# A change to a kernel

A Trainium2 kernel in raw Bass. Each change is traced through the code before it is run; then its result is given, and at the end why.

## The inputs

From the reference program:

~~~python
D_MODEL = 1024
BATCH = 1
SEQ = 512
DEPTH = 2
HEAD_DIM = 64
N_EVEN = (DEPTH + 1) // 2
N_ODD = DEPTH // 2
NORM_EPS = 1e-6
D_FF = ((8 * D_MODEL // 3 + 255) // 256) * 256
POOL_WINDOWS = (2, 4, 8, 16)
POOL_GROUPS = len(POOL_WINDOWS)
POOL_WIDTH = D_MODEL // 4
POOL_GC = POOL_WIDTH // POOL_GROUPS
ATTN_Q_HEADS = (3 * D_MODEL // 4) // HEAD_DIM
ATTN_KV_HEADS = ATTN_Q_HEADS // 3
GQA_GROUP = ATTN_Q_HEADS // ATTN_KV_HEADS
WINDOW = 128
ATTN_BLOCK = 128
ROPE_THETA = 10000.0
EVEN_IN = POOL_WIDTH + (ATTN_Q_HEADS + 2 * ATTN_KV_HEADS) * HEAD_DIM
EVEN_MIX = POOL_WIDTH + ATTN_Q_HEADS * HEAD_DIM
CONV_CH = D_MODEL // 2
CONV_K = 31
SSM_INNER = D_MODEL
SSM_HEAD_DIM = 64
SSM_HEADS = SSM_INNER // SSM_HEAD_DIM
SSM_GROUPS = 4
SSM_STATE = 128
SSM_CONV = 4
SSM_CHUNK = 128
SSM_XBC = SSM_INNER + 2 * SSM_GROUPS * SSM_STATE
ODD_IN = 2 * CONV_CH + SSM_INNER + SSM_XBC + 2 * SSM_HEADS
ODD_MIX = CONV_CH + SSM_INNER
GRID_W = 64
Q_BLOCK = 128
EPS = 1e-6
def setup_inputs(seed=0):
    out = dict(first_inputs(seed))
    for name, value in second_inputs(seed + 1).items():
        if name != "x":
            out[name + "_2"] = value
    return out
def setup_inputs(seed=0):
    import zlib
    import numpy as np
    out = dict(_drawn_inputs(seed))
    spreads = {}
    factors = {'ev_sink': 8.0,
     'cv_ln_b': 4.383,
     'ssm_conv_b': 2.782,
     'q_norm_g_2': 7.412,
     'k_norm_g_2': 7.501,
     'q_a_norm_g_2': 5.779}
    for name, (base, spread) in spreads.items():
        noise = np.random.default_rng([zlib.crc32(name.encode()), seed]).standard_normal(out[name].shape)
        drawn = base * np.exp(spread * noise) if base else spread * noise
        out[name] = jnp.asarray(drawn.astype(out[name].dtype))
    for name, factor in factors.items():
        out[name] = (out[name] * factor).astype(out[name].dtype)
    return out
~~~

## The kernel

This version passes the check below. Parts that the changes do not touch are left out, as marked.

~~~python
from contextlib import ExitStack
import concourse.bass as bass
import numpy as np
from concourse import mybir
P = 128
S = 512
D = 1024
KD = D // P
F = 2816
NF = F // P
EPS = 1e-6
RING = 4
AHEAD = 3
OPEN = 3
DOWN = (8, 8, 6)
ACCS = 4
STAT, SPREAD = 4, 5
SCORES, TURNED, HEADS = 4, 6, 7
F2 = 4096
NH = F2 // 2 // P
HD = 64
NEG = -1e30
POOL_W, Q_HEADS, KV_HEADS = 256, 12, 4
EVEN_PAIRS = [(0, 3), (1, 4), (2, 5), (6, 9), (7, 10), (8, 11)]
EVEN_ORDER = [("lin", 0), ("lin", 1), ("lin", 2), ("lin", 3), ("grp", 0), ("grp", 1), ("rot", 2)]
# ... lines 26 to 30 left out
SH, SG, SN = 16, 4, 128
ODD_LINS = 2 * CONV_T + 16 + 1 + 8
LOG_TERMS = 7
QR, KR = 3, 2
RAWS = 5
QK = 96
# ... lines 37 to 40 left out
class Counts:
    def __init__(self):
        self.blocks = 0
        self.tiles = 0
        self.hidden = 0
        self.sums = 0
        self.squares = 0
        self.norms = 0
        self.xr = 0
        self.xn = 0
        self.units = 0
        self.heads = 0
        self.marks = {}
    def at(self, name):
        return self.marks.get(name, 0)
    def copy(self):
        k = Counts()
        k.blocks, k.tiles, k.hidden, k.sums, k.squares = self.blocks, self.tiles, self.hidden, self.sums, self.squares
        k.norms, k.xr, k.xn, k.units, k.heads = self.norms, self.xr, self.xn, self.units, self.heads
        k.marks = dict(self.marks)
        return k
    def add(self, name, n):
        self.marks[name] = self.at(name) + n
# ... lines 64 to 72 left out
def build(nc, t, stop=99):
    with ExitStack() as ctx:
# ... lines 75 to 84 left out
        xh = sb("xh", [P, KD, S], F32R)
        xl = sb("xl", [P, KD, S], F32R)
# ... lines 87 to 90 left out
        meancol = sb("meancol", [P, 6])
        gains = sb("gains", [P, 20, KD])
        stat = sb("stat", [P, 2, 48])
        red = sb("red", [P, 3, 8])
        sq = sb("sq", [P, 2, S])
        sqsum = sb("sqsum", [P, S])
# ... lines 97 to 103 left out
        e_tab, e_wg, e_small, e_nsink, e_pw, e_u, e_a, e_qk, e_v, m_hi, m_lo = over(
# ... lines 105 to 122 left out
        b_tab, b_small, c_hi, c_lo, b_qk, b_va, krot, _, b_q, b_k, b_vb = over(
# ... lines 124 to 132 left out
        bank = [ctx.enter_context(nc.psum_tensor(f"bank{i}", [P, S], F32)) for i in range(8)]
# ... lines 134 to 136 left out
        w_rounded, w_rest = sem("w_rounded"), sem("w_rest")
        blocks_done, acc_drained = sem("blocks_done"), sem("acc_drained")
        silu_done, hh_done, hl_done = sem("silu_done"), sem("hh_done"), sem("hl_done")
        y_squared, sum_used = sem("y_squared"), sem("sum_used")
# ... lines 141 to 150 left out
        pooled, pool_rounded, pool_split = sem("pooled"), sem("pool_rounded"), sem("pool_split")
        scores_ready, rowmax_ready, probs_ready = sem("scores_ready"), sem("rowmax_ready"), sem("probs_ready")
        probs_scaled, probs_turned, turned_copied = sem("probs_scaled"), sem("probs_turned"), sem("turned_copied")
        attended, head_rounded, head_split = sem("attended"), sem("head_rounded"), sem("head_split")
# ... lines 155 to 167 left out
        def rest_done(g):
            return RING + g + 1
        def slot_free(g):
            return g + 1
        def block_done(g):
            return RING + g + 1
        def acc_free(n):
            return n + 1
        def drained(n):
            return ACCS + n + 1
# ... lines 178 to 193 left out
        def products(pe, out, slot, hi, lo, first, last):
            for k in range(len(hi)):
                wh, wl = w_hi[:, slot, k * P:(k + 1) * P], w_lo[:, slot, k * P:(k + 1) * P]
                pe.matmul(out, wh, hi[k], start=first and k == 0, stop=False)
                pe.matmul(out, wh, lo[k], start=False, stop=False)
                mm = pe.matmul(out, wl, hi[k], start=False, stop=last and k == len(hi) - 1)
            mm.then_inc(blocks_done, 1)
        def sum_squares(pe, src, first, mean=0, to=STAT):
            for n in range(4):
                mm = pe.matmul(bank[to][:, n:n + 1], src[:, n * P:(n + 1) * P], meancol[:, mean:mean + 1],
                               start=first and n == 0, stop=True, skip_group_check=True)
            mm.then_inc(squares_summed, 1)
        def spread(pe, c, to=SPREAD):
            pe.wait_ge(rstd_ready, c.norms + 1)
            for n in range(4):
                mm = pe.matmul(bank[to][:, n * P:(n + 1) * P], stat[:, 1, n:n + 1].to_broadcast([P, P]),
                               ident[:], start=True, stop=True)
            mm.then_inc(spread_ready, 1)
        def std(act, c, n, source=STAT):
            act.wait_ge(squares_summed, c.squares + n)
            act.activation(stat[:, 0, 0:4], bank[source][:, 0:4], ACT.Sqrt, bias=EPS).then_inc(std_ready, 1)
        def rstd(dve, c):
            dve.wait_ge(std_ready, c.at("std") + 1)
            dve.reciprocal(stat[:, 1, 0:4], stat[:, 0, 0:4]).then_inc(rstd_ready, 1)
            dve.wait_ge(spread_ready, c.norms + 1)
# ... lines 219 to 233 stand in the diff
            def scaled(k):
                if k >= 2:
# ... lines 236 to 289 left out
        def part(pe, out, slot, k, hi, lo, first, last):
            wh, wl = w_hi[:, slot, k * P:(k + 1) * P], w_lo[:, slot, k * P:(k + 1) * P]
            pe.matmul(out, wh, hi, start=first, stop=False)
            pe.matmul(out, wh, lo, start=False, stop=False)
            return pe.matmul(out, wl, hi, start=False, stop=last)
        def pre_pe(pe, c):
            B, T = c.blocks, c.tiles
            for j in range(OPEN):
                pe.wait_ge(acc_drained, acc_free(T + j))
            pe.wait_ge(w_rest, rest_done(B + OPEN - 1))
            for k in range(KD):
                pe.wait_ge(xl_ready, c.xn + k + 1)
                for j in range(OPEN):
                    mm = part(pe, bank[(T + j) % ACCS][:], (B + j) % RING, k, xh[:, k, :], xl[:, k, :], k == 0, k == KD - 1)
                    if k == KD - 1:
                        mm.then_inc(blocks_done, 1)
            pe.wait_ge(squares_added, c.at("added") + KD - 1)
# ... lines 307 to 315 stand in the diff
            c.add("sq", KD)
            c.add("added", KD - 1)
            c.squares += 1
            c.xn += KD
        def norm_pe(pe, c):
            pe.wait_ge(squares_added, c.at("added") + KD - 1)
            sum_squares(pe, sqsum, True)
            spread(pe, c)
        def norm_act(act, c, src, ready):
# ... lines 325 to 327 left out
            std(act, c, 1)
# ... lines 329 to 331 left out
        def norm_dve(dve, c, src, gain):
# ... lines 333 to 340 left out
            for k in range(KD):
# ... lines 342 to 344 left out
                dve.tensor_tensor(xl[:, k, :], tmp[:, k % 2, :], xh[:, k, :].bitcast(F32), ALU.subtract)\
                   .then_inc(xl_ready, 1)
            dve.wait_ge(xl_ready, c.xn + KD)
        def norm_end(c):
# ... lines 349 to 364 stand in the diff
                for j in range(4):
                    load(sp, it * 4 + (B + j), (B + j) % RING, t["ffn_up"][i, it * 4 + j])
            B += 2 * NF
            with sp.Fori(0, 2) as it:
                for m in range(4):
                    for b, nk in enumerate(DOWN):
                        j = 3 * m + b
                        load(sp, it * 12 + (B + j), (B + j) % RING,
                             t["ffn_down"][i, it * 4 + m][:, b * 1024:b * 1024 + nk * P])
        def ffn_pool(pool, c, i):
            B = c.blocks
            with pool.Fori(1, NF // 2) as it:
                for j in range(4):
                    rest_block(pool, it * 4 + (B + j), (B + j) % RING, 1024)
            B += 2 * NF
# ... lines 380 to 382 left out
        def ffn_pe(pe, c, i):
            B, T = c.blocks, c.tiles
            with pe.Fori(1, NF // 2) as it:
                for j in range(4):
                    pe.wait_ge(acc_drained, it * 4 + acc_free(T + j))
                    pe.wait_ge(w_rest, it * 4 + rest_done(B + j))
                    products(pe, bank[(T + j) % ACCS][:], (B + j) % RING,
# ... lines 390 to 402 stand in the diff
        def ffn_act(act, c, i):
            B, T, H = c.blocks, c.tiles, c.hidden
            def two(it, first):
                for n in range(2):
# ... lines 407 to 410 left out
                    act.wait_ge(acc_drained, it * 4 + drained(T + 2 * n))
# ... lines 412 to 415 left out
            with act.Fori(1, NF // 2) as it:
                two(it, False)
            c.tiles += 2 * NF
            for m in range(KD):
                for b in range(3):
                    round_ahead(act, B + 2 * NF + 3 * m + b)
                y_act(act, c, m, y)
            c.tiles -= 2 * NF
        def ffn_dve(dve, ch, c, i):
            B, T, H = c.blocks, c.tiles, c.hidden
            with dve.Fori(0, NF // 2) as it:
                for n in range(2):
                    dve.wait_ge(blocks_done, it * 4 + block_done(B + 2 * n))
                    dve.wait_ge(hl_done, it * 2 + (H + n + 1))
                    dve.tensor_tensor(sig[:, n, :], bank[(T + 2 * n) % ACCS][:], factor, ALU.mult)\
                       .then_inc(acc_drained, 1)
                    dve.wait_ge(blocks_done, it * 4 + block_done(B + 2 * n + 1))
                    dve.tensor_tensor(h[:, n, :], bank[(T + 2 * n + 1) % ACCS][:], factor, ALU.mult)\
                       .then_inc(acc_drained, 1)
                    dve.wait_ge(silu_done, it * 2 + (c.at("h") + n + 1))
                    dve.wait_ge(acc_drained, it * 4 + drained(T + 2 * n + 1))
                    dve.tensor_tensor(h[:, n, :], h[:, n, :], sig[:, n, :], ALU.mult).then_inc(h_ready, 1)
                    dve.wait_ge(hh_done, it * 2 + (H + n + 1))
                    dve.tensor_tensor(hl[:, it * 2 + n, :], h[:, n, :], hh[:, it * 2 + n, :].bitcast(F32),
                                      ALU.subtract).then_inc(hl_done, 1)
            c.tiles += 2 * NF
            y_begin(dve, ch)
            for m in range(KD):
                y_dve(dve, c, m, B + 2 * NF + 3 * m + 2)
                y_sum(dve, c, m)
            c.tiles -= 2 * NF
        def ffn_end(c):
            c.blocks += 2 * NF + 3 * KD
# ... lines 449 to 455 stand in the diff
                    for j in range(RING):
                        load(sp, it * RING + (g + j), (g + j) % RING, arr[it * RING + j])
# ... lines 458 to 466 left out
        def xs_of(hi, lo, n, first=0):
            return [hi[:, first + k, :] for k in range(n)], [lo[:, first + k, :] for k in range(n)]
# ... lines 469 to 473 left out
        def project(pe, c, tile, parts):
            pe.wait_ge(acc_drained, acc_free(tile))
            for b, (hi, lo) in enumerate(parts):
                products(pe, bank[tile % ACCS][:], take_block(pe, c), hi, lo, b == 0, b == len(parts) - 1)
        def project_values(pe, c, tile):
            pe.wait_ge(acc_drained, acc_free(tile))
            slot = take_block(pe, c)
            for n in range(4):
                out, tok = bank[tile % ACCS][:, n * P:(n + 1) * P], slice(n * P, (n + 1) * P)
                for k in range(KD):
# ... lines 484 to 486 left out
                    mm = pe.matmul(out, xl[:, k, tok], wh, start=False, stop=k == KD - 1)
            mm.then_inc(blocks_done, 1)
# ... lines 489 to 491 left out
        def y_begin(dve, ch):
            ch.link(dve.memset(sqsum[:], 0.0))
        def out_pe(pe, c, parts):
            for m in range(KD):
                project(pe, c, c.tiles + m, parts)
        def out_act(act, c, nblk, g0, y, done=0):
            for m in range(KD):
                for b in range(nblk):
                    if nblk * m + b >= done:
                        round_ahead(act, g0 + nblk * m + b)
                y_act(act, c, m, y)
        def out_dve(dve, ch, c, nblk, g0, y):
            y_begin(dve, ch)
            for m in range(KD):
                dve.wait_ge(blocks_done, block_done(g0 + nblk * m + nblk - 1))
                dve.tensor_copy(y[:, m, :], bank[(c.tiles + m) % ACCS][:]).then_inc(acc_drained, 1)
# ... lines 508 to 517 stand in the diff
                        pe.wait_ge(probs_ready, g - 1)
                    pe.matmul(bank[SCORES + g % 2][:, 0:u["keys"]], u["q"], u["k"], start=True, stop=True)\
                      .then_inc(scores_ready, 1)
                if 0 <= s - 2 < n:
                    u, g = units[s - 2], c.units + s - 2
                    pe.wait_ge(probs_scaled, g + 1)
                    if g:
                        pe.wait_ge(turned_copied, g)
                    for j in range(len(u["v"])):
                        mm = pe.transpose(bank[TURNED][:, j * P:(j + 1) * P], pbuf[:, g % 3, j * P:(j + 1) * P],
                                          ident[:])
                    mm.then_inc(probs_turned, 1)
                if 0 <= s - 3 < n:
                    u, g = units[s - 3], c.units + s - 3
                    pe.wait_ge(turned_copied, g + 1)
                    hd = c.heads + (s - 3) // 4
                    if (s - 3) % 4 == 0 and hd >= 2:
                        pe.wait_ge(head_split, hd - 1)
                    for j, v in enumerate(u["v"]):
# ... lines 537 to 546 stand in the diff
                    dve.wait_ge(scores_ready, g + 1)
                    if g >= 3:
                        dve.wait_ge(probs_turned, g - 2)
# ... lines 550 to 560 stand in the diff
                    dve.wait_ge(probs_ready, g + 1)
                    if u["mask"] is not None:
                        ch.link(dve.tensor_tensor(r[:, 4:5], r[:, 2:3], r[:, 3:4], ALU.add))
                        ch.link(dve.reciprocal(r[:, 5:6], r[:, 4:5]))
                    else:
# ... lines 566 to 577 stand in the diff
                    u, g = units[s], c.units + s
                    r = red[:, g % 3, :]
# ... lines 580 to 590 stand in the diff
                    if g >= 2:
                        act.wait_ge(attended, g - 1)
                    act.activation(ptb[:, g % 2, 0:u["keys"]], bank[TURNED][:, 0:u["keys"]], ACT.Copy)\
                       .then_inc(turned_copied, 1)
                if s - 4 >= 0 and (s - 4) % 4 == 3 and s - 4 < n:
                    u, g = units[s - 4], c.units + s - 4
                    act.wait_ge(attended, g + 1)
                    act.activation(u["hi"], bank[HEADS][u["half"], :], ACT.Copy).then_inc(head_rounded, 1)
        def attend_end(c, units):
            c.units += len(units)
            c.heads += len(units) // 4
        NB = S // P
        def even_units():
            units = []
            for j, pair in enumerate(EVEN_PAIRS):
                for side, head in enumerate(pair):
                    half = slice(side * HD, (side + 1) * HD)
                    keys = head // 3 // 2
                    for n in range(NB):
                        lo, hi = max(n - 1, 0), min(n + 1, NB - 1)
                        width = (hi - lo + 1) * P
# ... lines 612 to 618 stand in the diff
            return units
        def even_sp(sp, c):
            stream_sp(sp, c.blocks, t["ev_in"], 12)
# ... lines 622 to 625 left out
        def even_end(c):
            c.blocks += 20
            c.tiles += len(EVEN_ORDER)
# ... lines 629 to 633 left out
        def even_pe(pe, c):
            k = Counts()
            k.blocks = c.blocks + OPEN + 1
            for n, (kind, i) in list(enumerate(EVEN_ORDER))[OPEN + 1:]:
# ... lines 638 to 643 left out
                elif kind == "rot":
# ... lines 645 to 647 left out
                    pe.matmul(out, e_tab[:, 2432:2560], raw[:, i % 2, :], start=True, stop=True).then_inc(side_done, 1)
# ... lines 649 to 651 left out
                    pe.wait_ge(tables_loaded, 48)
                    pe.matmul(out, e_wg[:, i, :], e_pw[:, i, :], start=True, stop=True).then_inc(side_done, 1)
# ... lines 654 to 664 stand in the diff
            act.dma_start(e_wg[:], t["ev_wg"]).then_inc(tables_loaded, 16)
            act.dma_start(e_small[:], t["ev_small"]).then_inc(tables_loaded, 16)
            g = c.blocks
            for n, (kind, i) in enumerate(EVEN_ORDER):
# ... lines 669 to 672 left out
                if kind == "lin" and i >= 2:
                    act.wait_ge(blocks_done, block_done(g - 1))
                    act.activation(raw[:, i % 2, :], bank[(c.tiles + n) % ACCS][:], ACT.Copy).then_inc(raw_copied, 1)
# ... lines 676 to 684 stand in the diff
            ch.link(dve.memset(e_u[:], 0.0))
            ch.link(dve.tensor_scalar(e_nsink[:], e_small[:, 2:14], -1.0, None, ALU.mult))
            for q in range(2):
                ch.link(dve.tensor_tensor(e_tab[:, q * S:(q + 1) * S], e_tab[:, q * S:(q + 1) * S], factor, ALU.mult))
            side = c.at("side")
            for n, (kind, i) in enumerate(EVEN_ORDER):
                src = bank[(c.tiles + n) % ACCS][:]
                if kind == "lin" and i < 2:
                    dve.wait_ge(blocks_done, block_done(c.blocks + i))
                    dve.tensor_tensor(e_u[:, i, 8:8 + S], src, factor, ALU.mult).then_inc(acc_drained, 1)
                    dve.wait_ge(acc_drained, drained(c.tiles + n))
# ... lines 696 to 709 left out
                elif kind == "rot":
# ... lines 711 to 714 left out
                    dve.tensor_tensor(tmp[:, i % 2, :], src, e_tab[:, S:2 * S], ALU.mult).then_inc(acc_drained, 1)
                    dve.wait_ge(acc_drained, drained(c.tiles + n))
                    dve.tensor_tensor(e_qk[:, i - 2, :], e_qk[:, i - 2, :], tmp[:, i % 2, :], ALU.add)\
                       .then_inc(rotated, 1)
                elif kind == "grp":
# ... lines 720 to 723 left out
                    dve.tensor_tensor(m_lo[:, i, :], tmp[:, i, :], m_hi[:, i, :].bitcast(F32), ALU.subtract)\
                       .then_inc(pool_split, 1)
                    dve.wait_ge(pool_split, i + 1)
                else:
                    dve.wait_ge(blocks_done, block_done(c.blocks + 10 + i))
# ... lines 729 to 737 stand in the diff
        LAST = 2 * CONV_T + 25
        PRODUCTS_AT = 0
        LN_AT = 48
        def odd_sp(sp, c):
            stream_sp(sp, c.blocks, t["od_in"], ODD_LINS)
            g = c.blocks + ODD_LINS
            for m in range(KD):
                for b, nk in enumerate((8, 4)):
                    n = 2 * m + b
                    load(sp, g + n, (g + n) % RING, t["od_out"][m][:, b * 1024:b * 1024 + nk * P])
# ... lines 748 to 795 left out
        def odd_pe(pe, c):
# ... lines 797 to 803 left out
            for n in range(4):
                tok = slice(n * P, (n + 1) * P)
                pe.transpose(bank[T % ACCS][:, n * 32:(n + 1) * 32], work[0:32, 2, tok], ident[0:32, 0:32])
                mm = pe.transpose(bank[T % ACCS][:, P + n * 32:P + (n + 1) * 32], o_r[:, tok], ident[0:32, 0:32])
            mm.then_inc(side_done, 1)
            def turn(j):
                pe.wait_ge(acc_drained, acc_free(T + 1 + j))
                pe.wait_ge(xbc_done, 16)
                n, half = j // 2, j % 2
                for q in range(4):
                    mm = pe.transpose(bank[(T + 1 + j) % ACCS][:, q * P:(q + 1) * P],
# ... lines 815 to 821 left out
            for s in range(n + 2):
# ... lines 823 to 844 left out
                if s < n:
                    head, st = units[s]
                    if s >= 2:
                        pe.wait_ge(exps_ready, s - 1)
                    for d, (lo, hi, mask) in enumerate(((st * P, S, o_mask[:, 0, :]), (0, (st + 1) * P, o_mask[:, 1, :]))):
# ... lines 850 to 853 left out
                        mm = pe.matmul(out[:, st * P:(st + 1) * P], identb[:], mask, start=False, stop=True,
                                       skip_group_check=True)
                    mm.then_inc(decays_spread, 1)
                if 0 <= s - 2 < n:
                    head, st = units[s - 2]
                    half, pair = slice(head % 2 * HD, (head % 2 + 1) * HD), head // 2
# ... lines 860 to 872 left out
            B, T = c.blocks + ODD_LINS, T + 9
# ... lines 874 to 893 left out
        def odd_act(act, c):
# ... lines 895 to 899 left out
            B, T = c.blocks, c.tiles
# ... lines 901 to 968 left out
        def odd_dve(dve, ch, c):
            B, T = c.blocks, c.tiles
# ... lines 971 to 1069 left out
            def scale_in(j):
                n, half = j // 2, j % 2
# ... lines 1072 to 1083 left out
            for s in range(n + 3):
# ... lines 1085 to 1106 left out
                if s < n:
                    head, st = units[s]
# ... lines 1109 to 1137 left out
        SIDES2 = ([("spread", i) for i in range(RAWS)] + [("spread", RAWS), ("spread", RAWS + 1), ("rotkr", 0)]
# ... lines 1139 to 1143 left out
        ORDER2 = LINS2 + SIDES2 + UPS2
        UP_HEADS = (3, 3, 2)
# ... lines 1146 to 1156 stand in the diff
        def mix2_sp(sp, c, i):
            g = c.blocks
            stream_sp(sp, g, t["b_in"][i], len(LINS2))
            g += len(LINS2)
            for b, n in enumerate(UP_HEADS):
                w = QR * QK
# ... lines 1163 to 1195 left out
        def mix2_pe(pe, c):
# ... lines 1197 to 1199 left out
            def sums(i):
                pe.wait_ge(x_squared, c.at("sq") + i + 1)
                col = stat_cols(norm_group(i))
                for n in range(4):
                    src = sq[:, i % 2, n * P:(n + 1) * P]
                    if i < RAWS:
                        mm = pe.matmul(bank[STAT][:, col.start + 2 * n:col.start + 2 * n + 2], src, meancol[:, 4:6],
                                       start=i == 0 and n == 0, stop=True, skip_group_check=True)
                    else:
                        m = 2 if i < RAWS + QR else 3
                        mm = pe.matmul(bank[STAT][:, col.start + n:col.start + n + 1], src, meancol[:, m:m + 1],
                                       start=False, stop=True, skip_group_check=True)
                mm.then_inc(squares_summed, 1)
            for n, (kind, i) in enumerate(ORDER2):
# ... lines 1214 to 1220 left out
                elif kind == "spread":
# ... lines 1222 to 1224 left out
                    for m in range(4):
                        many = 2 if i < RAWS else 1
                        for half in range(many):
                            r = stat[:, 1, col + many * m + half:col + many * m + half + 1].to_broadcast([P, P // many])
                            rows = slice(half * HD, (half + 1) * HD) if many == 2 else slice(0, P)
                            mm = pe.matmul(out[rows, m * P:(m + 1) * P], r, ident[:], start=True, stop=True)
# ... lines 1231 to 1247 left out
                elif kind == "up":
# ... lines 1249 to 1253 left out
                    for q in range(QR):
# ... lines 1255 to 1258 left out
                        mm = pe.matmul(out[0:QK, :], wl, c_hi[:, q, :], start=False, stop=q == QR - 1)
                    mm.then_inc(blocks_done if i % 3 == 2 or i == 7 else up_done, 1)
                elif kind == "kn":
# ... lines 1262 to 1264 left out
                    for q in range(KR):
# ... lines 1266 to 1269 left out
                        mm = pe.matmul(out, wl, c_hi[:, QR + q, :], start=False, stop=q == KR - 1)
                    mm.then_inc(blocks_done if i == 3 else up_done, 1)
                else:
# ... lines 1273 to 1275 left out
                    for m in range(4):
                        tok = slice(m * P, (m + 1) * P)
                        for q in range(KR):
# ... lines 1279 to 1282 left out
                            mm = pe.matmul(out[:, tok], c_lo[:, QR + q, tok], wh, start=False, stop=q == KR - 1)
                    mm.then_inc(blocks_done if i == 3 else up_done, 1)
                if 1 <= n <= len(NORMS2):
                    sums(n - 1)
# ... lines 1287 to 1304 stand in the diff
                    out = bank[k.tiles % ACCS][:]
                    for j in range(4):
# ... lines 1307 to 1310 left out
                        mm = pe.matmul(out, wl, hi[:, j, :], start=False, stop=j == 3)
                    if q:
                        mm.then_inc(blocks_done, 1)
                    k.tiles += 1
            pe.wait_ge(merged_split, KD * (c.at("tables") + 1))
            out_pe(pe, k, [xs_of(mm_hi, mm_lo, KD)])
        def mix2_act(act, c, layer):
            act.wait_ge(blocks_done, block_done(c.blocks - 1))
# ... lines 1319 to 1323 left out
            for n, (kind, i) in enumerate(ORDER2):
# ... lines 1325 to 1338 left out
                elif kind == "va":
                    act.wait_ge(squares_summed, c.squares + len(NORMS2))
                    act.activation(stat[:, 0, :], bank[STAT][:, 0:48], ACT.Sqrt, bias=EPS).then_inc(std_ready, 1)
                elif kind == "spread" and i >= RAWS:
                    for q in range(QR if i == RAWS else KR):
                        j = q if i == RAWS else QR + q
                        if q == (QR if i == RAWS else KR) - 1:
                            act.wait_ge(acc_drained, drained(T + n))
# ... lines 1347 to 1349 left out
                elif kind == "up":
                    act.wait_ge(blocks_done if i % 3 == 2 or i == 7 else up_done, block_done(g - 1) if i % 3 == 2 or i == 7
                                else ups(c, i))
                    act.activation(raw[0:QK, (1 + i) % 2, :], src[0:QK, :], ACT.Copy).then_inc(raw_copied, 1)
                elif kind == "rotkr":
                    act.wait_ge(rotated, c.at("rotated") + 1)
# ... lines 1356 to 1364 stand in the diff
                for q in range(2):
                    round_ahead(act, g)
                    g += 1
                    act.wait_ge(acc_drained, drained(T + 4 * m + q))
                    act.activation(work[:, q, :], work[:, q, :], ACT.Sigmoid,
                                   bias=b_small[:, 8 + KD * q + m:9 + KD * q + m]).then_inc(gate_ready, 1)
# ... lines 1371 to 1378 left out
        def mix2_dve(dve, ch, c):
            T, B, L = c.tiles, c.blocks, c.at("tables")
# ... lines 1381 to 1383 left out
            for n, (kind, i) in enumerate(ORDER2):
# ... lines 1385 to 1438 left out
                elif kind == "rotup":
# ... lines 1440 to 1442 left out
                    dve.tensor_tensor(work[0:QK, 0, :], src[0:QK, :], b_tab[0:QK, SIN_B:SIN_B + S], ALU.mult).then_inc(acc_drained, 1)
                    dve.wait_ge(acc_drained, drained(T + n))
                    dve.tensor_tensor(b_q[0:QK, i, :], b_q[0:QK, i, :], work[0:QK, 0, :], ALU.add).then_inc(rotated, 1)
                elif kind == "kn":
                    if i == 3:
                        dve.wait_ge(blocks_done, block_done(B + len(LINS2) + 3))
                    else:
                        dve.wait_ge(up_done, 11 * L + 5 + i + 1)
                    ch.link(dve.tensor_copy(b_k[0:HD, 2 * i, :], src[0:HD, :]))
                    dve.tensor_copy(b_k[0:HD, 2 * i + 1, :], src[HD:P, :]).then_inc(acc_drained, 1)
                elif kind == "vb":
                    if i == 3:
                        dve.wait_ge(blocks_done, block_done(B + len(LINS2) + 4))
                    else:
# ... lines 1457 to 1465 stand in the diff
                for q in range(2):
                    dve.wait_ge(blocks_done, block_done(g + 3 * m + q))
                    dve.tensor_tensor(work[:, q, :], bank[(T + 4 * m + q) % ACCS][:], factor, ALU.mult).then_inc(acc_drained, 1)
                dve.wait_ge(gate_ready, 2 * (G + m) + 2)
                dve.wait_ge(blocks_done, block_done(g + 3 * m + 2))
                if G + m:
                    dve.wait_ge(merged_split, G + m)
                dve.tensor_tensor(work[:, 2, :], work[:, 0, :], bank[(T + 4 * m + 2) % ACCS][:], ALU.mult).then_inc(acc_drained, 1)
                dve.tensor_tensor(work[:, 3, :], work[:, 1, :], bank[(T + 4 * m + 3) % ACCS][:], ALU.mult).then_inc(acc_drained, 1)
                dve.wait_ge(acc_drained, drained(T + 4 * m + 3))
# ... lines 1476 to 1480 left out
            out_dve(dve, ch, k, 1, g + 3 * KD, y)
        def ffn2_end(c):
# ... lines 1483 to 1489 stand in the diff
                stream_sp(sp, g, t["b_ffn_up"][i, part], NH)
                stream_sp(sp, g + NH, t["b_ffn_down"][i, part], 2 * KD)
                g += NH + 2 * KD
        def ffn2_pool(pool, c):
            stream_pool(pool, c.blocks + RING, 2 * (NH + 2 * KD) - RING)
        def ffn2_pe(pe, c):
            B, T = c.blocks, c.tiles
            for part in range(2):
                with pe.Fori(1 - part, NH // 4) as it:
                    for j in range(4):
                        pe.wait_ge(acc_drained, it * 4 + acc_free(T + j))
                        pe.wait_ge(w_rest, it * 4 + rest_done(B + j))
# ... lines 1502 to 1513 stand in the diff
                T += KD
        def ffn2_act(act, c):
            B, T, H = c.blocks, c.tiles, c.hidden
# ... lines 1517 to 1520 left out
            def square_relu(it, j):
                act.wait_ge(acc_drained, it * 4 + drained(T + j))
                act.wait_ge(hl_done, it * 4 + (H + j + 1))
                act.activation(h[:, j % 2, :], sig[:, j % 2, :], ACT.Square)
                act.activation(hh2[:, it * 4 + j, :], sig[:, j % 2, :], ACT.Square).then_inc(hh_done, 1)
            for part in range(2):
# ... lines 1527 to 1530 left out
                with act.Fori(1 - part, NH // 4) as it:
                    for j in range(4):
                        four(it, j)
                B += NH
                T += NH
                H += NH
                k = c.copy()
                k.tiles = T
                for m in range(KD):
# ... lines 1540 to 1545 stand in the diff
                B += 2 * KD
                T += KD
        def ffn2_dve(dve, ch, c):
            B, T, H = c.blocks, c.tiles, c.hidden
            for part in range(2):
                with dve.Fori(0, NH // 4) as it:
                    for j in range(4):
                        dve.wait_ge(blocks_done, it * 4 + block_done(B + j))
                        dve.scalar_tensor_tensor(out=sig[:, j % 2, :], in0=bank[(T + j) % ACCS][:], scalar=0.0,
                                                 in1=factor, op0=ALU.max, op1=ALU.mult).then_inc(acc_drained, 1)
                        dve.wait_ge(hh_done, it * 4 + (H + j + 1))
                        dve.tensor_tensor(hl2[:, it * 4 + j, :], h[:, j % 2, :], hh2[:, it * 4 + j, :].bitcast(F32),
                                          ALU.subtract).then_inc(hl_done, 1)
# ... lines 1559 to 1718 left out
    mask = np.concatenate([np.where(j >= q, 0, NEG), np.zeros((P, P)), np.where(j <= q, 0, NEG)], 1)
# ... lines 1720 to 1723 left out
def rotation(n, width, first=0):
# ... lines 1725 to 1733 left out
        half = dim // 2
# ... lines 1735 to 1747 left out
    gate, up, down = a["ffn_w_gate"], a["ffn_w_up"], a["ffn_w_down"]
# ... lines 1749 to 1763 left out
        half = slice(g % 2 * HD, g % 2 * HD + HD)
# ... lines 1765 to 1824 left out
~~~

## The check

Each version is built for the chip and then run in the instruction-level simulator with its race detector on. The run must end, and the outputs must be finite and agree with the reference within bounds. A version can fail by a data race, a semaphore race, a deadlock, NaN or inf, wrong values, a read of memory that it has not written, or a refusal by the build. The simulator fills memory that was never written with NaN and refuses most reads of bytes that still belong to an earlier tile.

## Change 1, to the kernel above

~~~diff
--- before.py
+++ after.py
@@ -219,15 +219,17 @@
         def post_pe(pe, c):
             pe.wait_ge(sum_used, 2 + c.sums)
             sum_squares(pe, sqsum, True)
+            pe.wait_ge(y_squared, c.at("ysq"))
+            sum_squares(pe, sq[:, 1, :], False)
             spread(pe, c)
         def post_act(act, c):
-            std(act, c, 1)
+            std(act, c, 2)
         def post_dve(dve, c):
             rstd(dve, c)
         def post_end(c):
             c.norms += 1
             c.add("std", 1)
-            c.squares += 1
+            c.squares += 2
             c.xr += KD
         def grow_dve(dve, ch, c, gain, y, low):
             at = {}
@@ -307,9 +309,11 @@
             sum_squares(pe, sqsum, True)
             pe.wait_ge(acc_drained, acc_free(T + OPEN))
             pe.wait_ge(w_rest, rest_done(B + OPEN))
-            products(pe, bank[(T + OPEN) % ACCS][:], (B + OPEN) % RING,
-                     [xh[:, k, :] for k in range(KD)], [xl[:, k, :] for k in range(KD)], True, True)
-            spread(pe, c)
+            for k in range(KD):
+                if k == KD // 2:
+                    spread(pe, c)
+                mm = part(pe, bank[(T + OPEN) % ACCS][:], (B + OPEN) % RING, k, xh[:, k, :], xl[:, k, :], k == 0, k == KD - 1)
+            mm.then_inc(blocks_done, 1)
         def pre_end(c):
             c.norms += 1
             c.add("std", 1)
@@ -349,16 +353,21 @@
             pre_end(c)
             c.add("xnr", KD)
         def y_act(act, c, m, y):
+            act.wait_ge(sum_used, c.sums + m + 1)
+            if m == KD - 1:
+                load_sqrt(act)
             act.wait_ge(acc_drained, drained(c.tiles + m))
-            act.wait_ge(sum_used, c.sums + m + 1)
             act.activation(sq[:, m % 2, :], y[:, m, :], ACT.Square).then_inc(y_squared, 1)
+        def load_sqrt(act):
+            act.activation(red[:, 0, 7:8], meancol[:, 0:1], ACT.Sqrt)
         def y_dve(dve, c, m, blk):
             dve.wait_ge(blocks_done, block_done(blk))
             dve.tensor_copy(y[:, m, :], bank[(c.tiles + m) % ACCS][:]).then_inc(acc_drained, 1)
         def y_sum(dve, c, m):
-            dve.wait_ge(y_squared, c.sums + m + 1)
-            dve.wait_ge(sum_used, 2 + c.sums + m)
-            dve.tensor_tensor(sqsum[:], sqsum[:], sq[:, m % 2, :], ALU.add).then_inc(sum_used, 1)
+            if m < KD - 1:
+                dve.wait_ge(y_squared, c.at("ysq") + m + 1)
+                dve.wait_ge(sum_used, 2 + c.sums + m)
+                dve.tensor_tensor(sqsum[:], sqsum[:], sq[:, m % 2, :], ALU.add).then_inc(sum_used, 1)
         def ffn_sp(sp, c, i):
             B = c.blocks
             with sp.Fori(0, NF // 2) as it:
@@ -390,13 +399,13 @@
                              [xh[:, k, :] for k in range(KD)], [xl[:, k, :] for k in range(KD)], True, True)
             B += 2 * NF
             T += 2 * NF
-            pe.wait_ge(hl_done, 2 + c.hidden + NF)
             with pe.Fori(0, 2) as it:
                 for m in range(4):
                     pe.wait_ge(acc_drained, it * 4 + acc_free(T + m))
                     for b, nk in enumerate(DOWN):
                         j = 3 * m + b
                         pe.wait_ge(w_rest, it * 12 + rest_done(B + j))
+                        pe.wait_ge(hl_done, 2 + c.hidden + 8 * b + nk)
                         products(pe, bank[(T + m) % ACCS][:], (B + j) % RING,
                                  [hh[:, 8 * b + k, :] for k in range(nk)], [hl[:, 8 * b + k, :] for k in range(nk)],
                                  b == 0, b == 2)
@@ -449,7 +458,8 @@
             c.tiles += 2 * NF + KD
             c.hidden += NF
             c.add("h", NF)
-            c.sums += KD
+            c.sums += KD - 1
+            c.add("ysq", KD)
         def stream_sp(sp, g, arr, n):
             if n >= RING:
                 with sp.Fori(0, n // RING) as it:
@@ -508,10 +518,13 @@
                 y_sum(dve, c, m)
         def out_end(c):
             c.tiles += KD
-            c.sums += KD
-        def attend_pe(pe, c, units):
+            c.sums += KD - 1
+            c.add("ysq", KD)
+        def attend_pe(pe, c, units, fill):
             n = len(units)
             for s in range(n + 3):
+                if s in fill:
+                    fill[s]()
                 if s < n:
                     u, g = units[s], c.units + s
                     if g >= 2:
@@ -537,10 +550,10 @@
                         mm = pe.matmul(bank[HEADS][u["half"], u["n"] * P:(u["n"] + 1) * P], v,
                                        ptb[:, g % 2, j * P:(j + 1) * P], start=j == 0, stop=j == len(u["v"]) - 1)
                     mm.then_inc(attended, 1)
-        def attend_dve(dve, ch, c, units, scale):
+        def attend_dve(dve, ch, c, units):
             n = len(units)
             at = {}
-            for s in range(n + 5):
+            for s in range(n + 6):
                 if s < n:
                     u, g = units[s], c.units + s
                     r = red[:, g % 3, :]
@@ -550,11 +563,11 @@
                     if u["mask"] is not None:
                         ch.link(dve.tensor_tensor_reduce(pbuf[:, g % 3, 0:u["keys"]], bank[SCORES + g % 2][:, 0:u["keys"]],
                                                          u["mask"], 1.0, NEG, ALU.add, ALU.max, r[:, 0:1]))
-                        dve.tensor_scalar(r[:, 1:2], r[:, 0:1], -scale, u["nsink"], ALU.mult, ALU.min)\
+                        dve.tensor_scalar(r[:, 1:2], r[:, 0:1], -u["scale"], u["nsink"], ALU.mult, ALU.min)\
                            .then_inc(rowmax_ready, 1)
                     else:
                         ch.link(dve.reduce_max(r[:, 0:1], bank[SCORES + g % 2][:, 0:u["keys"]], mybir.AxisListType.X))
-                        dve.tensor_scalar(r[:, 1:2], r[:, 0:1], -scale, None, ALU.mult).then_inc(rowmax_ready, 1)
+                        dve.tensor_scalar(r[:, 1:2], r[:, 0:1], -u["scale"], None, ALU.mult).then_inc(rowmax_ready, 1)
                 if 0 <= s - 1 < n:
                     u, g = units[s - 1], c.units + s - 1
                     r = red[:, g % 3, :]
@@ -566,12 +579,12 @@
                         ch.link(dve.reciprocal(r[:, 5:6], r[:, 2:3]))
                     dve.tensor_scalar(pbuf[:, g % 3, 0:u["keys"]], pbuf[:, g % 3, 0:u["keys"]], r[:, 5:6], None,
                                       ALU.mult).then_inc(probs_scaled, 1)
-                if s - 4 >= 0 and (s - 4) % 4 == 3 and s - 4 < n:
-                    u, hd = units[s - 4], (s - 4) // 4
+                if s - 5 >= 0 and (s - 5) % 4 == 3 and s - 5 < n:
+                    u, hd = units[s - 5], (s - 5) // 4
                     dve.wait_ge(head_rounded, c.heads + hd + 1)
                     dve.tensor_tensor(u["lo"], bank[HEADS][u["half"], :], u["hi"].bitcast(F32), ALU.subtract)\
                        .then_inc(head_split, 1)
-        def attend_act(act, c, units, scale):
+        def attend_act(act, c, units):
             n = len(units)
             for s in range(n + 5):
                 if s < n:
@@ -580,11 +593,11 @@
                     act.wait_ge(rowmax_ready, g + 1)
                     if u["mask"] is not None:
                         act.activation(pbuf[:, g % 3, 0:u["keys"]], pbuf[:, g % 3, 0:u["keys"]], ACT.Exp,
-                                       bias=r[:, 1:2], scale=scale, accum_out=r[:, 2:3])
+                                       bias=r[:, 1:2], scale=u["scale"], accum_out=r[:, 2:3])
                         act.activation(r[:, 3:4], u["sink"], ACT.Exp, bias=r[:, 1:2]).then_inc(probs_ready, 1)
                     else:
                         act.activation(pbuf[:, g % 3, 0:u["keys"]], bank[SCORES + g % 2][:, 0:u["keys"]], ACT.Exp,
-                                       bias=r[:, 1:2], scale=scale, accum_out=r[:, 2:3]).then_inc(probs_ready, 1)
+                                       bias=r[:, 1:2], scale=u["scale"], accum_out=r[:, 2:3]).then_inc(probs_ready, 1)
                 if 0 <= s - 2 < n:
                     u, g = units[s - 2], c.units + s - 2
                     act.wait_ge(probs_turned, g + 1)
@@ -612,7 +625,7 @@
                         off = 0 if n else P
                         units.append(dict(
                             q=e_qk[half, 2 + j, n * P:(n + 1) * P], k=e_qk[half, keys, lo * P:(hi + 1) * P],
-                            keys=width, mask=e_tab[:, 1024 + off:1024 + off + width], n=n, half=half,
+                            keys=width, scale=HD ** -0.5, mask=e_tab[:, 1024 + off:1024 + off + width], n=n, half=half,
                             sink=e_small[:, 2 + head:3 + head], nsink=e_nsink[:, head:head + 1],
                             v=[e_v[:, keys, m * P + half.start:m * P + half.stop] for m in range(lo, hi + 1)],
                             hi=m_hi[half, 2 + j, :], lo=m_lo[half, 2 + j, :]))
@@ -654,11 +667,26 @@
             pe.wait_ge(acc_drained, drained(c.tiles + len(EVEN_ORDER) - 1))
             pe.wait_ge(rotated, 8)
             units = even_units()
-            attend_pe(pe, c, units)
-            pe.wait_ge(head_split, c.heads + 12)
-            pe.wait_ge(pool_split, 2)
-            k.tiles = c.tiles + len(EVEN_ORDER)
-            out_pe(pe, k, [xs_of(m_hi, m_lo, KD)])
+            B, T = c.blocks + 12, c.tiles + len(EVEN_ORDER)
+            def columns_of(ks):
+                for q in ks:
+                    for m in range(OPEN):
+                        mm = part(pe, bank[(T + m) % ACCS][:], (B + m) % RING, q, m_hi[:, q, :], m_lo[:, q, :],
+                                  q == 0, q == KD - 1)
+                        if q == KD - 1:
+                            mm.then_inc(blocks_done, 1)
+            def pooled_part():
+                pe.wait_ge(pool_split, 2)
+                pe.wait_ge(w_rest, rest_done(B + OPEN - 1))
+                columns_of((0,))
+            attend_pe(pe, c, units, {len(units) + 1: pooled_part, len(units) + 2: lambda: columns_of((1,))})
+            pe.wait_ge(head_split, c.heads + len(units) // 4 - 2)
+            columns_of(range(2, KD - 1))
+            pe.wait_ge(head_split, c.heads + len(units) // 4)
+            columns_of((KD - 1,))
+            k.blocks = B + OPEN
+            for m in range(OPEN, KD):
+                project(pe, k, T + m, [xs_of(m_hi, m_lo, KD)])
         def even_act(act, c):
             act.wait_ge(blocks_done, block_done(c.blocks - 1))
             act.dma_start(e_tab[:], t["tab_even"]).then_inc(tables_loaded, 16)
@@ -676,9 +704,9 @@
                 if kind == "grp":
                     act.wait_ge(acc_drained, drained(c.tiles + n))
                     act.activation(m_hi[:, i, :], tmp[:, i, :], ACT.Copy).then_inc(pool_rounded, 1)
-            attend_act(act, c, even_units(), HD ** -0.5)
-            k = Counts()
-            k.tiles, k.sums = c.tiles + len(EVEN_ORDER), c.sums
+            attend_act(act, c, even_units())
+            k = c.copy()
+            k.tiles += len(EVEN_ORDER)
             out_act(act, k, 1, c.blocks + 12, y)
         def even_dve(dve, ch, c):
             dve.wait_ge(tables_loaded, 48)
@@ -729,9 +757,9 @@
                     scale_values(dve, e_v[:, i, :], src)
             dve.wait_ge(acc_drained, drained(c.tiles + len(EVEN_ORDER) - 1))
             dve.wait_ge(rotated, 8)
-            attend_dve(dve, ch, c, even_units(), HD ** -0.5)
-            k = Counts()
-            k.tiles, k.sums = c.tiles + len(EVEN_ORDER), c.sums
+            attend_dve(dve, ch, c, even_units())
+            k = c.copy()
+            k.tiles += len(EVEN_ORDER)
             out_dve(dve, ch, k, 1, c.blocks + 12, y)
         SIGN, BACK, MASK_F, MASK_B = 0, 1, 2, 2 + P
         CW, CB_, LG, LB, SW, SB, DS, NG, DTB, ALOG = 0, 124, 128, 132, 136, 200, 216, 224, 232, 233
@@ -1146,11 +1174,11 @@
         def mix2_blocks():
             return [1024] * len(LINS2) + [n * QR * QK for n in UP_HEADS] + [1024, 1024] + [1024] * (3 * KD) + [1024] * KD
         def grouped_units():
-            return [dict(q=b_qk[half, j, n * P:(n + 1) * P], k=b_qk[half, 4, :], keys=S, mask=None, n=n, half=half,
+            return [dict(q=b_qk[half, j, n * P:(n + 1) * P], k=b_qk[half, 4, :], keys=S, scale=HD ** -0.5, mask=None, n=n, half=half,
                          v=[b_va[:, m * P + half.start:m * P + half.stop] for m in range(4)], hi=ya_hi[half, j, :], lo=ya_lo[half, j, :])
                     for j in range(4) for half in (slice(0, HD), slice(HD, P)) for n in range(4)]
         def latent_units():
-            return [dict(q=b_q[0:QK, head, n * P:(n + 1) * P], k=b_k[0:QK, head, :], keys=S, mask=None, n=n, half=half,
+            return [dict(q=b_q[0:QK, head, n * P:(n + 1) * P], k=b_k[0:QK, head, :], keys=S, scale=QK ** -0.5, mask=None, n=n, half=half,
                          v=[b_vb[:, head // 2, m * P + half.start:m * P + half.stop] for m in range(4)], hi=yb_hi[half, head // 2, :],
                          lo=yb_lo[half, head // 2, :])
                     for head in range(8) for half in (slice(head % 2 * HD, head % 2 * HD + HD),) for n in range(4)]
@@ -1287,18 +1315,18 @@
             pe.wait_ge(acc_drained, drained(c.tiles + len(ORDER2) - 1))
             pe.wait_ge(rotated, c.at("rotated") + RAWS + 1 + 8)
             pe.wait_ge(kr_copied, c.at("tables") + 1)
-            units = grouped_units()
-            attend_pe(pe, k, units)
-            attend_end(k, units)
-            units = latent_units()
-            attend_pe(pe, k, units)
-            attend_end(k, units)
-            pe.wait_ge(head_split, k.heads)
             k.tiles = c.tiles + len(ORDER2)
+            units = grouped_units() + latent_units()
+            def gate():
+                project(pe, k, k.tiles, [xs_of(xh, xl, KD)])
+                k.tiles += 1
+            attend_pe(pe, k, units, {len(units) + 1: gate, len(units) + 2: gate})
             for m in range(KD):
-                for q in range(2):
-                    project(pe, k, k.tiles, [xs_of(xh, xl, KD)])
-                    k.tiles += 1
+                if m:
+                    gate()
+                    gate()
+                else:
+                    pe.wait_ge(head_split, c.heads + len(units) // 4)
                 slot = take_block(pe, k)
                 for q, (hi, lo) in enumerate(((ya_hi, ya_lo), (yb_hi, yb_lo))):
                     pe.wait_ge(acc_drained, acc_free(k.tiles))
@@ -1356,9 +1384,7 @@
                     act.activation(b_k[HD:QK, :, :], krot[HD:QK, :].unsqueeze(1).broadcast_to([QK - HD, 8, S]), ACT.Copy)\
                        .then_inc(kr_copied, 1)
             k = c.copy()
-            for units, scale in ((grouped_units(), HD ** -0.5), (latent_units(), QK ** -0.5)):
-                attend_act(act, k, units, scale)
-                attend_end(k, units)
+            attend_act(act, k, grouped_units() + latent_units())
             T += len(ORDER2)
             G = KD * c.at("tables")
             for m in range(KD):
@@ -1457,9 +1483,7 @@
                         dve.wait_ge(up_done, 11 * L + 8 + i + 1)
                     dve.tensor_copy(b_vb[:, i, :], src[:]).then_inc(acc_drained, 1)
             k = c.copy()
-            for units, scale in ((grouped_units(), HD ** -0.5), (latent_units(), QK ** -0.5)):
-                attend_dve(dve, ch, k, units, scale)
-                attend_end(k, units)
+            attend_dve(dve, ch, k, grouped_units() + latent_units())
             T += len(ORDER2)
             G, g = KD * L, B + len(LINS2) + 5
             for m in range(KD):
@@ -1483,7 +1507,8 @@
             c.blocks += 2 * (NH + 2 * KD)
             c.tiles += 2 * (NH + KD)
             c.hidden += 2 * NH
-            c.sums += KD
+            c.sums += KD - 1
+            c.add("ysq", KD)
         def ffn2_sp(sp, c, i):
             g = c.blocks
             for part in range(2):
@@ -1502,12 +1527,12 @@
                         products(pe, bank[(T + j) % ACCS][:], (B + j) % RING, *xs_of(xh, xl, KD), True, True)
                 B += NH
                 T += NH
-                pe.wait_ge(hl_done, 2 + c.hidden + NH * (part + 1))
                 with pe.Fori(0, 2) as it:
                     for m in range(4):
                         pe.wait_ge(acc_drained, it * 4 + acc_free(T + m))
                         for b in range(2):
                             pe.wait_ge(w_rest, it * 8 + rest_done(B + 2 * m + b))
+                            pe.wait_ge(hl_done, 2 + c.hidden + NH * part + 8 * (b + 1))
                             products(pe, bank[(T + m) % ACCS][:], (B + 2 * m + b) % RING,
                                      *xs_of(hh2, hl2, 8, 8 * b), b == 0, b == 1)
                 B += 2 * KD
@@ -1540,6 +1565,8 @@
                     for b in range(2):
                         round_ahead(act, B + 2 * m + b)
                     if part:
+                        if m == KD - 1:
+                            load_sqrt(act)
                         act.wait_ge(acc_drained, drained(T + m))
                         act.wait_ge(sum_used, c.sums + m + 1)
                         act.activation(sq[:, m % 2, :], y_b[:, m, :], ACT.Square).then_inc(y_squared, 1)
~~~

### Trace

1. Hunks in order.
- post_pe/post_act/post_end: a second `sum_squares` on `sq[:, 1, :]` into bank 4; `squares` +2.
- pre_pe: fourth open block done with `part`, `spread` (bank 5) placed at k = 4.
- y_act/y_sum: waits reordered, `load_sqrt` writes `red[:, 0, 7:8]`, seven sums instead of eight, new mark `ysq`.
- ffn_pe and ffn2_pe: `hl_done` wait moved inside the block loop.
- ffn_end, out_end, ffn2_end: `sums` +7, `ysq` +8.
- attend_*: `fill` hook, per-unit `scale`, head split one step later.
- even_pe: output blocks B..B+2 started inside attention (banks 0-3). even_act/dve: `c.copy()`.
- mix2: the two unit lists joined, two gate products moved into the tail.
- ffn2_act: `load_sqrt`.

2. Post sum. Tile m = 7 is squared to `sq[:, 7 % 2]` = slot 1, the slot PE reads. Seven sums give `sum_used` = 2 + old sums + 7, which equals `2 + c.sums` after the end function. `y_squared` rises by 8 per output stage and `ysq` by 8; ffn2 squares only `if part`, so 8 there too. In bank 4 the first call has start only at n = 0, which clears the bank's bits on all four quadrants; n = 1..3 overwrite. The second call has no start, so all four columns add, as the Trainium skill states for set bits. `std(act, c, 2)` waits both calls and `squares` advances by 2. The sum is complete.

3. Is `sq` overwritten too early? y_act(m) waits `c.sums + m + 1`, meaning sums 0..m-2 of this stage. For m = 7: sums 0..5, and the slot-1 reader is sum 5. At m = 0 of the next stage the threshold is one below the previous stage's total, so it does not itself cover sum 6, the last reader of slot 0. Is something else covering it? PE waits `2 + c.sums`, sum 6 included, before its sums; ACT's `std` waits for both. ACT is therefore ordered behind sum 6 and PE's read of slot 1 before any later stage. Closed by `act.wait_ge(squares_summed, c.squares + n)`.

4. The memset of `sqsum` in the next stage follows DVE's `rstd`, which waits `std_ready`, behind PE's reads. `y_sum` at m = 7 is skipped, but DVE's later touch of y comes after `spread_ready`, which lies behind `y_squared` 8.

5. load_sqrt. Writer ACT, target column 7 of `red` row 0; the printed attention columns are 0 to 5. `meancol` column 0 is the default column of PE's mean products; an earlier `std` on ACT waited for such a product, so it is written and ordered. No printed line reads column 7. Operands are SBUF on ScalarE, legal.

6. pre_pe. `spread` waits `rstd_ready`, fed by `sum_squares(sqsum, True)` issued just above; no link of that chain requires the fourth block. Accumulating bank (T+3)%4 is not bank 5, so the start in `spread` clears other bits. Three matmuls per k, stop at k = 7, one `blocks_done`. Count unchanged. `xh`, `xl` are only read here.

7. b = 0: 2+H+8; b = 1: 2+H+16; b = 2: 2+H+16+6 = 2+H+22 = 2+H+NF. Reads are `hl[:, 8*b+k]`, k < nk, so the last index is 21. DVE increments in index order and each increment follows `hh_done`, so `hh` is covered. For ffn2: 8(b+1) gives 8, 16 with NH = 16, plus NH*part. Could PE block DVE? DVE's hidden loop needs only up blocks, all issued before. Bank reuse keeps `acc_free(T + m)`. Closed.

8. Even fill. n = 48, so the fills come at s = 49 and 50. Earlier `drained(c.tiles + len(EVEN_ORDER) - 1)` frees all four accumulators. Columns 0 and 1 are pool tiles; `pool_split` 2 covers both. Blocks B..B+2 need `rest_done(B+2)`: the input blocks end at B-1, and with AHEAD = 3 the rounding before attention should reach B+2, the same depth that pre_pe's OPEN = 3 uses. The body of `round_ahead` is left out. Afterwards `head_split` c.heads+10 covers heads 0..9, columns 2..6; `range(2, 7)` matches. Then 12 covers column 7. `k.blocks = B + 3`, projects m = 3..7 use tiles T+3.. . ACT's y_act(0) waits DVE's drain of T, reached after block B; round_ahead for the fourth block needs a slot already finished. No cycle.

9. Head split moved. Head h splits on DVE at step 4h+8. PE starts head h+2 at step 4(h+2)+3 = 4h+11, waiting for that split. DVE step 4h+8 needs scores of PE step 4h+8 and `head_rounded` from ACT step 4h+7, which needs `attended` from PE step 4h+6. All lie before PE step 4h+11. Last: s = n+4, inside n+6. Does DVE's later read of bank 7 collide? Head h+1 occupies the other 64 partitions, other quadrants, allowed by the skill's bank × quadrant rule; head h+2 waits.

10. Joined lists in mix2: 32 + 32 units, 16 heads. Last grouped half is 64-127, first latent half 0-63, so the alternation holds. `g` runs on as before, so pbuf, red and ptb rotation and bank 4/5 parity are unchanged. Scales ride with each unit: HD and QK kept. All latent operands were waited for before attention by the printed `drained`, `rotated` and `kr_copied` waits.

11. Gates. `k.tiles = c.tiles + len(ORDER2)` precedes; fills use T and T+1, blocks g and g+1, inside the three rounded ahead. For m = 0 the merge then takes block g+2, tiles T+2 and T+3, matching DVE's `T + 4 * m + 2`. The `head_split` wait stands before the merge reads ya and yb. DVE drains gates only after attention, and PE never waits for that within the fills.

12. Marks. `y_sum` reads `at("ysq")`; even now copies c, mix2 copies c. What object the odd mixer passes to `out_dve`, and the sum lines of ffn2_dve, are left out; nothing printed shows a mismatch.

13. Weighing: every printed count agrees. The riskiest new access is PE's read of `sq[:, 1, :]`, closed by `pe.wait_ge(y_squared, c.at("ysq"))` before it and the doubled `squares_summed` wait after it. The remaining doubt is the left-out odd and ffn2 lines. The forecast is a pass.

Verdict before the run: it passes the check (chance of passing: 82 in 100).

### Result

The version passed the check.

## Why change 1 passed

A near version failed with a data race:

~~~text
PsumBankConflict: PSUM bank conflict (core 0): Activation READ(bank3) and the earlier DVE READ(bank3) both use PSUM bank 3, partitions 0-31, and nothing orders them: the earlier instruction is DVE instruction #125 and engine Activation is only synchronized with DVE instructions through #123.
Prior Instruction I-19094 : DVE TensorCopy wait:S[blocks_done]>=72 out=[dt.float32@y_set+3584:[[4096, 128], [1, 512]]] in=[dt.float32@bank3_set:[[512, 128], [1, 512]]]  update:S[acc_drained]++1
[cut]
~~~

From that version to this one:

~~~diff
--- before.py
+++ after.py
@@ -353,13 +353,10 @@
             pre_end(c)
             c.add("xnr", KD)
-        def y_act(act, c, m, y, blk):
+        def y_act(act, c, m, y):
             act.wait_ge(sum_used, c.sums + m + 1)
-            if m < KD - 1:
-                act.wait_ge(acc_drained, drained(c.tiles + m))
-                act.activation(sq[:, m % 2, :], y[:, m, :], ACT.Square).then_inc(y_squared, 1)
-            else:
+            if m == KD - 1:
                 load_sqrt(act)
-                act.wait_ge(blocks_done, block_done(blk))
-                act.activation(sq[:, m % 2, :], bank[(c.tiles + m) % ACCS][:], ACT.Square).then_inc(y_squared, 1)
+            act.wait_ge(acc_drained, drained(c.tiles + m))
+            act.activation(sq[:, m % 2, :], y[:, m, :], ACT.Square).then_inc(y_squared, 1)
         def load_sqrt(act):
             act.activation(red[:, 0, 7:8], meancol[:, 0:1], ACT.Sqrt)
@@ -432,5 +429,5 @@
                 for b in range(3):
                     round_ahead(act, B + 2 * NF + 3 * m + b)
-                y_act(act, c, m, y, B + 2 * NF + 3 * m + 2)
+                y_act(act, c, m, y)
             c.tiles -= 2 * NF
         def ffn_dve(dve, ch, c, i):
@@ -513,5 +510,5 @@
                     if nblk * m + b >= done:
                         round_ahead(act, g0 + nblk * m + b)
-                y_act(act, c, m, y, g0 + nblk * m + nblk - 1)
+                y_act(act, c, m, y)
         def out_dve(dve, ch, c, nblk, g0, y):
             y_begin(dve, ch)
@@ -709,6 +706,6 @@
                     act.activation(m_hi[:, i, :], tmp[:, i, :], ACT.Copy).then_inc(pool_rounded, 1)
             attend_act(act, c, even_units())
-            k = Counts()
-            k.tiles, k.sums = c.tiles + len(EVEN_ORDER), c.sums
+            k = c.copy()
+            k.tiles += len(EVEN_ORDER)
             out_act(act, k, 1, c.blocks + 12, y)
         def even_dve(dve, ch, c):
@@ -762,6 +759,6 @@
             dve.wait_ge(rotated, 8)
             attend_dve(dve, ch, c, even_units())
-            k = Counts()
-            k.tiles, k.sums = c.tiles + len(EVEN_ORDER), c.sums
+            k = c.copy()
+            k.tiles += len(EVEN_ORDER)
             out_dve(dve, ch, k, 1, c.blocks + 12, y)
         SIGN, BACK, MASK_F, MASK_B = 0, 1, 2, 2 + P
~~~

In `y_act` the last square could most easily have broken. At `m == KD - 1` ACT could square either PSUM or the SBUF copy, while DVE's `tensor_copy` in `y_dve` reads the same bank. The passing version reads `y[:, m, :]` after `act.wait_ge(acc_drained, drained(c.tiles + m))`, so ACT starts only once DVE's copy is done and touches no bank.

The near version instead waited `block_done(blk)` and read `bank[(c.tiles + m) % ACCS]`. `blocks_done` orders both readers behind PE but not against each other. The message fits the FFN call: `blocks_done` >= 72 is `RING + 67 + 1`, and 44 + 21 + 2 = 67 from `B = 0`; 44 + 7 = 51 gives bank 3; `y_set+3584` is 7 × 512. The `sum_used` wait there reaches only sum 5, and the last copy waited for is m = 6's, likely #123.

The deciding rule is in the message and also in the Trainium skill's PSUM page: two engines on one bank × quadrant need an order, reads against reads included.

`c.copy()` protects a second point. `Counts()` in `even_dve` has `ysq` 0, so `y_sum` would accept squares counted by an earlier stage. Not run; the bank conflict came first.

On a chip. No chip run of this version is shown, and a pass in the simulator leaves that open.

The trace in hindsight. The forecast was right. Steps 2 and 3 decided it: they close the new PE read of `sq[:, 1, :]` and the reuse of both `sq` slots, with counts that recompute. The trace never tested whether ACT's last square reads SBUF or PSUM, which is where the near version broke; step 1 lists only "waits reordered". Step 12 says "even now copies c" without stating that a fresh `Counts()` would leave `ysq` at 0. Steps 8 and 11 rested on the left-out body of `round_ahead`, step 6 on left-out norm lines, and step 12 on the left-out odd and ffn2 lines; the pass settles these doubts in the simulator only.

To carry over. When a change moves a ScalarE read between a PSUM bank and its SBUF copy, check that a wait orders it and the other engine reading that bank, one behind the other, not merely each behind the matmul. When a new count is added, check that every counter object passed on to code that reads it carries it.
